# A change to a kernel

A Trainium2 kernel in raw Bass. Each change is traced through the code before it is run; then its result is given, and at the end why.

## The inputs

From the reference program:

~~~python
D_MODEL = 1024
BATCH = 1
SEQ = 256
DEPTH = 2
ROPE_THETA = 10000.0
NORM_EPS = 1e-6
QBLK = 128
NEG = -1e30
A_HEADS = 6
A_HEAD_DIM = 64
A_CONFIGS = ((128, 1), (512, 4), (2048, 16))
B_HEADS = 6
B_NOPE = 64
B_ROPE = 32
B_V = 64
B_Q_LORA = 384
B_KV_LORA = 128
C_HEADS = 4
C_QK = 32
C_V = 2 * C_QK
C_SUBLN_EPS = 1e-5
A_WIDTH = A_HEADS * A_HEAD_DIM
B_WIDTH = B_HEADS * B_V
C_WIDTH = C_HEADS * C_V
MIX_WIDTH = A_WIDTH + B_WIDTH + C_WIDTH
IN_SPLITS = (A_WIDTH, A_WIDTH, A_WIDTH,
             B_Q_LORA, B_KV_LORA, B_ROPE,
             C_HEADS * 2 * C_QK, C_HEADS * 2 * C_QK, C_WIDTH)
IN_COLS = int(sum(IN_SPLITS))
D_FF = 4 * D_MODEL
DEPTH_2 = 4
N_MIXERS = 3
N_RET = len(range(0, DEPTH_2, N_MIXERS))
N_CF = len(range(1, DEPTH_2, N_MIXERS))
N_SC = len(range(2, DEPTH_2, N_MIXERS))
RET_HEADS = 4
RET_DK = D_MODEL // RET_HEADS
RET_VDIM = 2 * D_MODEL
RET_DV = RET_VDIM // RET_HEADS
RET_CHUNK = 128
RET_IN = 2 * D_MODEL + 2 * RET_VDIM
ROPE_BASE = 10000.0
def setup_inputs(seed=0):
    out = dict(first_inputs(seed))
    for name, value in second_inputs(seed + 1).items():
        if name != "x":
            out[name + "_2"] = value
    return out
def setup_inputs(seed=0):
    import zlib
    import numpy as np
    out = dict(_drawn_inputs(seed))
    spreads = {}
    factors = {'mla_q_norm_g': 7.759,
     'mla_kv_norm_g': 3.167,
     'cf_b_pw1_2': 6.71,
     'cf_b_dw_2': 3.241,
     'cf_ln_b_2': 7.594,
     'cf_b_pw2_2': 4.181}
    for name, (base, spread) in spreads.items():
        noise = np.random.default_rng([zlib.crc32(name.encode()), seed]).standard_normal(out[name].shape)
        drawn = base * np.exp(spread * noise) if base else spread * noise
        out[name] = jnp.asarray(drawn.astype(out[name].dtype))
    for name, factor in factors.items():
        out[name] = (out[name] * factor).astype(out[name].dtype)
    return out
~~~

## The kernel

This version passes the check below. Parts that the changes do not touch are left out, as marked.

~~~python
from contextlib import ExitStack
import math
import concourse.bass as bass
from concourse import mybir
F32 = mybir.dt.float32
F32R = mybir.dt.float32r
I32 = mybir.dt.int32
ALU = mybir.AluOpType
ACT = mybir.ActivationFunctionType
AX = mybir.AxisListType
P = 128
D = 1024
S = 256
NT = S // P
KC = D // P
FF = 4 * D
DEPTH1, DEPTH2 = 2, 4
AH, AD = 6, 64
BH, BN, BR, BV = 6, 64, 32, 64
BQ, BKV = 384, 128
CH, CQ, CV = 4, 32, 64
# ... lines 22 to 35 left out
RING = 4
Z_LEN, TAP_SETS = 284, 8
Z_ACT = ((0, 0), (1, 0), (2, 1), (3, 1), (0, 2), (1, 3))
AHEAD = 3
TW = 2048
# ... lines 41 to 67 left out
ALL = "attn mlp1 mlpf mlp2 ret cf sc"
# ... lines 69 to 73 left out
        self.index = index
        self.tile0 = sum(TILES[k] for k, _ in SECTIONS[:index])
        self.tiles = TILES[self.kind]
    def slot(self, c):
        return (self.tile0 + c) % RING
# ... lines 79 to 82 left out
        self.sem = sem
        self.base = [sum(incs.get(k, 0) for k, _ in SECTIONS[:i]) for i in range(len(SECTIONS) + 1)]
    def at(self, sec, n):
        v = n + self.base[sec.index]
        return max(v, 0) if isinstance(v, int) else v
class Chain:
    def __init__(self, eng, sem):
        self.eng, self.sem, self.n = eng, sem, 0
# ... lines 91 to 97 left out
def build(nc, a, out):
    ctx = ExitStack()
    with ctx:
        def sb(name, shape, dt=F32):
            return ctx.enter_context(nc.sbuf_tensor(name, shape, dt))
        def sem(name):
            return ctx.enter_context(nc.semaphore(name))
        w_raw = sb("w_raw", [P, RING, TW])
        w_hi = sb("w_hi", [P, RING, TW], F32R)
        w_lo = sb("w_lo", [P, RING, TW], F32R)
        x = sb("x_res", [P, NT, D])
        xT = sb("xT", [P, KC, 2, S], F32R)
        xT_h, xT_l = xT[:, :, 0, :], xT[:, :, 1, :]
# ... lines 111 to 115 left out
        ident = sb("ident", [P, P])
        rope = sb("rope", [P, NT, 96])
        masks = sb("masks", [P, 2, 384])
# ... lines 119 to 121 left out
        lam_rows = sb("lam_rows", [P, DEPTH1, 4 * CQ])
        sub_g = sb("sub_g", [P, DEPTH1, CV])
        st = sb("st", [P, 120])
        pos_i = sb("pos_i", [P, NT], I32)
        z_even = sb("z_even", [P, 4, 2, Z_LEN])
        first_g = sb("first_g", [P, KC])
        ps = ctx.enter_context(nc.psum_tensor("ps", [P, 8, 512], F32))
# ... lines 129 to 137 left out
        tmp, tmp2 = region(15360, 1024), region(0, 1024)
        rows = region(11072, 1024)
        s_ang, s_n, s_r, s_inv = region(8000, NT, 128), region(8256, NT, 128), region(8512, NT, 128), region(8768, 128)
# ... lines 141 to 195 left out
        mhalf = sb("mhalf", [P, 8])
        raw_in = [sem(f"raw_in{i}") for i in range(RING)]
        hi_ready = [sem(f"hi_ready{i}") for i in range(RING)]
        lo_ready = [sem(f"lo_ready{i}") for i in range(RING)]
        used = [sem(f"used{i}") for i in range(RING)]
# ... lines 201 to 208 left out
        xT_ready = Stage(sem("xT_ready"), times(8, ALL))
        xT_hi = Stage(sem("xT_hi"), times(16, ALL))
# ... lines 211 to 273 left out
        conv_e = Stage(sem("conv_e"), {"cf": KC})
        conv_a = Stage(sem("conv_a"), {"cf": KC})
        conv_T = Stage(sem("conv_T"), {"cf": 3})
        silu_done = Stage(sem("silu_done"), {"cf": 4})
        bias_in = Stage(sem("bias_in"), {"cf": 16})
        hh_ready = Stage(sem("hh_ready"), {"cf": 4})
# ... lines 280 to 286 stand in the diff
        angle_ready, sin_ready, lam_sum, lam_exp = sem("angle_ready"), sem("sin_ready"), sem("lam_sum"), sem("lam_exp")
        halves_ready = sem("halves_ready")
        vec_step, pool_step, act_step = sem("vec_step"), sem("pool_step"), sem("act_step")
        stored = sem("stored")
        sections = [Section(i) for i in range(len(SECTIONS))]
        pairs = [(sections[i - 1] if i else None, sec) for i, sec in enumerate(sections)]
# ... lines 293 to 299 stand in the diff
        def norm_gain(sec, c):
            return first_g[:, c:c + 1] if sec.index == 0 else gain(*norm_of(sec), c)
        def before_cf(sec):
            return sec.index + 1 < len(sections) and sections[sec.index + 1].kind == "cf"
# ... lines 304 to 356 left out
        def row_load(name, src, n=D):
# ... lines 358 to 360 left out
        row_loads = [row_load("ln1", a["ln1_g"]), row_load("ln2", a["ln2_g"]),
# ... lines 362 to 366 left out
        def tiles_of(sec):
# ... lines 368 to 403 left out
            elif sec.kind == "sc":
                w = a["sc_w_in_2"][0].rearrange("(c p) n -> p c n", p=P)
                outs = list(down_tiles(a["sc_w_out_2"][0], D))
                for n in range(16):
                    if n in SC_OUT:
                        yield outs[SC_OUT.index(n)]
# ... lines 410 to 418 left out
        def _(sp):
            def load(sec, c, view):
                slot = sec.slot(c)
                sp.wait_ge(lo_ready[slot], sec.fill(c))
# ... lines 423 to 433 stand in the diff
                sp.dma_start(out[0, t * P:(t + 1) * P, :], x[:, t, :]).then_inc(stored, 16)
            sp.wait_ge(stored, 16 * NT)
        @block.tensor
        def _(pe):
            def tile_ready(sec, c):
                slot = sec.slot(c)
                pe.wait_ge(lo_ready[slot], sec.fill(c) + 1)
                return slot
            def three(dst, lh, ll, rh, rl, start, stop):
                pe.matmul(dst, lh, rh, start=start, stop=False)
                pe.matmul(dst, lh, rl, start=False, stop=False)
                return pe.matmul(dst, ll, rh, start=False, stop=stop)
            def keep_busy(bank, n):
                for _ in range(n):
# ... lines 448 to 454 stand in the diff
                        keep_busy(*((7, 2) if t == 0 else (1, 4)))
                    if sec.kind in ("cf", "sc"):
                        pe.wait_ge(xn_ready.sem, xn_ready.at(sec, t + 1))
# ... lines 458 to 464 stand in the diff
                return sec.kind in ("cf", "sc") or (prev is not None and prev.kind == "mlpf")
            def wide_part(sec, c, t, kc, n, wsl, bank, off, start, stop):
                slot = sec.slot(c)
# ... lines 468 to 474 stand in the diff
                        for kl in range(4):
                            if t == 0 and h == 1 and kl == 2 and prev is not None and not slow_feed(prev, sec):
                                feed_x(prev, sec, 1)
                            ins = wide_part(sec, h, t, 4 * h + kl, 512, slice(kl * 512, (kl + 1) * 512), t, 0,
                                            h == 0 and kl == 0, h == 1 and kl == 3)
                        if t == 1:
                            ins.then_inc(used[sec.slot(h)], 1)
                    if t == 0 and slow_feed(prev, sec):
                        feed_x(prev, sec, 1)
            def first_ups(prev, sec):
                for t in range(NT):
                    for j in range(2):
                        tile_ready(sec, j)
# ... lines 488 to 492 left out
                        if t == 1:
                            ins.then_inc(used[sec.slot(j)], 1)
# ... lines 495 to 506 left out
            def wide(sec, c, n, h, bank0):
# ... lines 508 to 514 left out
                ins.then_inc(used[slot], 1)
            def up(sec, bank, c, between=None):
# ... lines 517 to 524 left out
                ins.then_inc(used[slot], 1)
            def up_halves(sec, k, c, between=None):
# ... lines 527 to 539 left out
                ins.then_inc(used[slot], 1)
# ... lines 541 to 548 left out
            def down(sec, k, c, first=False):
# ... lines 550 to 555 left out
                ins.then_inc(used[slot], 1)
            def last_downs(sec, k, c, then, late=False):
# ... lines 558 to 561 left out
                for i, t, h in parts:
# ... lines 563 to 568 left out
                    if t == 1 and h == 1:
                        ins.then_inc(used[slot], 1)
# ... lines 571 to 594 left out
            def attn(prev, sec, then):
                first_group(prev, sec)
                def turn_rows():
                    pe.wait_ge(rows_in, 16 * len(row_loads))
# ... lines 599 to 802 left out
            def ret(prev, sec, then):
# ... lines 804 to 840 left out
                for h in range(RH):
                    for kt in range(2):
                        for c in range(2):
                            cq, ck = 2 * h + c, 8 + 2 * h + c
                            dst = ps[:, 4 + h, 0:S] if kt == 0 else ps[:, 4 + h, S:S + P]
# ... lines 846 to 876 left out
                ins.then_inc(used[slot], 1)
# ... lines 878 to 883 left out
            def cf(prev, sec, then):
# ... lines 885 to 923 left out
                pe.wait_ge(conv_a.sem, conv_a.at(sec, KC))
# ... lines 925 to 939 left out
            def sc(prev, sec, then):
# ... lines 941 to 955 left out
                down(sec, 0, SC_OUT[0], first=True)
                ups(2)
                ups(3)
# ... lines 959 to 967 stand in the diff
                        after = sections[sec.index + 1]
                        if done == slow_feed(sec, after):
                            feed_x(sec, after, 0)
                dict(attn=attn, mlp1=mlp, mlpf=mlp, mlp2=mlp, ret=ret, cf=cf, sc=sc)[sec.kind](prev, sec, then)
        @block.scalar
        def _(act):
            def prepare(sec, c):
                if sec.tile0 + c + AHEAD >= N_TILES:
                    return
                slot, fill = sec.slot(c + AHEAD), sec.fill(c + AHEAD)
# ... lines 978 to 983 stand in the diff
                slot, fill, part = sec.slot(c + AHEAD), sec.fill(c + AHEAD), slice(i * TW // 2, (i + 1) * TW // 2)
                if i == 0:
                    act.wait_ge(raw_in[slot], fill * 16 + 16)
                    act.wait_ge(used[slot], fill)
                    act.activation(w_hi[:, slot, part], w_raw[:, slot, part], ACT.Copy)
                else:
                    act.activation(w_hi[:, slot, part], w_raw[:, slot, part], ACT.Copy).then_inc(hi_ready[slot], 1)
            def load_row(sec):
                i = sec.layer
                src = (a["final_g"].rearrange("(a n) -> a n", a=1) if sec.kind == "mlpf"
                       else a["norm_g_2"][i, 3:4] if sec.kind == "mlp2" else a["norm_g_2"][i, 1:2])
                act.dma_start(row[:], src.to_broadcast([P, D])).then_inc(row_in.sem, 16)
            def sum_added(prev, t):
                if prev.kind in POST.split():
                    for h in range(2):
                        b = 2 * t + h
                        act.wait_ge(post_sq.sem, post_sq.at(prev, b - 1))
                        if prev.kind == "cf":
                            act.wait_ge(hh_ready.sem, hh_ready.at(prev, b + 1))
                            src = chh[:, t, h * 512:(h + 1) * 512]
                        elif b < 3:
                            act.wait_ge(acc_ready.sem, acc_ready.at(prev, b + 1))
                            src = ps[:, b, :]
                        else:
                            act.wait_ge(used[prev.slot(prev.tiles - 1)], prev.fill(prev.tiles - 1) + 1)
                            src = ps[:, b, :]
                        scale = r2[:, t:t + 1] if prev.kind == "mlp2" else 1.0
                        act.activation(two(junk)[:, h, :], src, ACT.Square, scale=scale, accum_out=pss[:, b:b + 1]).then_inc(post_sq.sem, 1)
# ... lines 1012 to 1014 left out
            def sum_x(prev, sec, t):
                if prev is not None:
                    act.wait_ge(x_half.sem, x_half.at(prev, 2 * t + 2))
                act.wait_ge(ss_ready.sem, ss_ready.at(sec, t))
                act.activation(junk, x[:, t, :], ACT.Square, accum_out=ss[:, t:t + 1]).then_inc(ss_ready.sem, 1)
# ... lines 1020 to 1027 stand in the diff
                    if t == 1 and sec is not None and sec.kind in ("cf", "sc"):
                        act.wait_ge(ss_ready.sem, ss_ready.at(sec, 1))
                    if prev is not None:
                        sum_added(prev, t)
                    if sec is None:
                        continue
# ... lines 1034 to 1039 stand in the diff
                    prepare(sec, -1)
# ... lines 1041 to 1049 stand in the diff
                if sec.kind not in ("attn", "mlp1"):
                    if prev is not None:
                        act.wait_ge(x_half.sem, x_half.at(prev, 4))
                    load_row(sec)
            def mlp(prev, sec):
                begin(prev, sec)
                for t in range(NT):
                    if t == 0:
                        act.wait_ge(wu_ready.sem, wu_ready.at(sec, 1))
                    else:
                        act.wait_ge(used[sec.slot(1)], sec.fill(1) + 1)
                    act.activation(relu[:, t, :], ps[:, t, :], ACT.Relu).then_inc(relu_done.sem, 1)
                    prepare(sec, t)
                for k in range(2):
                    act.wait_ge(uT_ready.sem, uT_ready.at(sec, k + 1))
                    act.activation(u_h[:, k, :, :].rearrange("p a b -> p (a b)"), ps[:, 4 + k, :], ACT.Copy).then_inc(feed_hi.sem, 1)
# ... lines 1066 to 1068 left out
                for k in range(2, STEPS):
                    act.wait_ge(used[sec.slot(2 * k - 2)], sec.fill(2 * k - 2) + 1)
                    act.wait_ge(sum_done.sem, sum_done.at(sec, k - 3))
                    act.activation(two(ulow[:, k % 2, :]), ps[:, up_bank(k):up_bank(k) + 2, S:2 * S], ACT.Copy).then_inc(low_sb.sem, 1)
                    prepare(sec, 2 * k - 1)
                    act.wait_ge(used[sec.slot(2 * k - 1)], sec.fill(2 * k - 1) + 1)
                    act.wait_ge(sq_done.sem, sq_done.at(sec, k + 1))
                    act.activation(u_h[:, k % 2, :, :].rearrange("p a b -> p (a b)"), sq[:, k % 2, :], ACT.Copy).then_inc(feed_hi.sem, 1)
                    prepare(sec, 2 * k)
            def evac(sec, g, n=512):
                tile = 2 * g + 3 if sec.kind == "attn" and g >= 3 else 2 * g + 1
                act.wait_ge(used[sec.slot(tile)], sec.fill(tile) + 1)
# ... lines 1081 to 1084 left out
                elif g < 8:
                    dst = rqk[:, 0, 512 * g:512 * g + 512] if g < 4 else rv[:, 0, 512 * (g - 4):512 * (g - 3)]
# ... lines 1087 to 1097 left out
            def attn(prev, sec):
# ... lines 1099 to 1116 left out
                for c in range(4):
                    act.wait_ge(lat_T.sem, lat_T.at(sec, c // 2 + 1))
                    act.activation(u_h[:, c // 2, c % 2, :], ps[:, 4 + c // 2, (c % 2) * S:(c % 2 + 1) * S], ACT.Copy,
                                   scale=gain("qn" if c < 3 else "kvn", sec.layer, c % 3)).then_inc(lat_hi.sem, 1)
# ... lines 1121 to 1124 left out
                for t in range(NT):
                    if t == 0:
                        act.wait_ge(uq_ready.sem, uq_ready.at(sec, 1))
                    else:
                        act.wait_ge(used[sec.slot(UQ)], sec.fill(UQ) + 1)
# ... lines 1130 to 1134 left out
                def block_out(m):
# ... lines 1136 to 1140 left out
                    act.activation(qkT[0:d, b % 2, :], ps[0:d, 4, :], ACT.Copy).then_inc(qkT_sb.sem, 1)
                for s in range(STAGES):
# ... lines 1143 to 1146 left out
                    if s == LATE - 1:
                        act.wait_ge(feed_T.sem, feed_T.at(sec, 1))
                        act.activation(u_h[:, 0, :, :].rearrange("p a b -> p (a b)"), ps[:, 4, :], ACT.Copy).then_inc(feed_hi.sem, 1)
                    m = map_at(s - 3)
                    if ends_set(m) and set_of(m) % 2:
# ... lines 1152 to 1155 left out
                        act.activation(pT[:, e % 3, :], ps[:, 6, 0:384], ACT.Copy).then_inc(pT_a.sem, 1)
# ... lines 1157 to 1166 left out
                    if m is not None and m >= C_MAPS and m % 2:
                        i = pv_of(set_of(m))
                        act.wait_ge(pv_ready.sem, pv_ready.at(sec, i + 1))
                        if i == CH + 5:
                            act.wait_ge(used[sec.slot(OUT_TILE)], sec.fill(OUT_TILE) + 1)
                        act.activation(pair_out(i)[0], ps[:, 7, 0:S], ACT.Copy).then_inc(feed_hi.sem, 1)
# ... lines 1173 to 1183 left out
            def ret(prev, sec):
# ... lines 1185 to 1199 left out
                for b in range(0, 8, 2):
# ... lines 1201 to 1203 left out
                    act.activation(rqkT[:, 2 * b:2 * b + 2, :].rearrange("p a b -> p (a b)"), ps[:, 4 + b % 4, :],
                                   ACT.Copy).then_inc(qk_a.sem, 1)
# ... lines 1206 to 1218 left out
                def high(k):
                    act.wait_ge(feed_T.sem, feed_T.at(sec, k + 1))
                    if k >= 2:
                        act.wait_ge(used[sec.slot(24 + k - 2)], sec.fill(24 + k - 2) + 1)
# ... lines 1223 to 1237 left out
            def cf(prev, sec):
                def conv_out(c):
                    act.wait_ge(conv_e.sem, conv_e.at(sec, c + 1))
                    act.activation(ccv[:, c, :], ps[:, c % 4, 0:S], ACT.Identity, bias=gain("bdw", 0, c)).then_inc(conv_a.sem, 1)
                begin(prev, sec)
                for t in range(NT):
                    if t == 0:
                        act.wait_ge(wu_ready.sem, wu_ready.at(sec, 1))
                    else:
                        act.wait_ge(used[sec.slot(1)], sec.fill(1) + 1)
                    act.activation(cwide[:, t, :], ps[:, t, :], ACT.Copy).then_inc(wu_sb.sem, 1)
                for j in range(4):
# ... lines 1250 to 1254 left out
                    else:
                        act.wait_ge(used[sec.slot(2 * j + 1)], sec.fill(2 * j + 1) + 1)
# ... lines 1257 to 1274 left out
                act.dma_start(cbias, a["cf_b_pw2_2"].to_broadcast([P, D])).then_inc(bias_in.sem, 16)
# ... lines 1276 to 1279 left out
                for k in range(4):
# ... lines 1281 to 1288 left out
                    if k >= 2:
                        act.wait_ge(used[sec.slot(8 + k - 2)], sec.fill(8 + k - 2) + 1)
                    act.activation(u_h[:, k % 2, :, :], csl[:, k % 2, :, :], ACT.Copy).then_inc(feed_hi.sem, 1)
                    if k >= 2:
                        prepare(sec, 7 + k)
            def sc(prev, sec):
                def high(k):
                    act.wait_ge(y_ready.sem, y_ready.at(sec, k + 1))
                    if k >= 2:
                        act.wait_ge(used[sec.slot(SC_OUT[k - 2])], sec.fill(SC_OUT[k - 2]) + 1)
                    act.activation(u_h[:, k % 2, :, :], sy[:, k % 2, :, :], ACT.Copy).then_inc(feed_hi.sem, 1)
                begin(prev, sec)
                for t in range(NT):
                    if t == 0:
                        act.wait_ge(wu_ready.sem, wu_ready.at(sec, 1))
                    else:
                        act.wait_ge(used[sec.slot(1)], sec.fill(1) + 1)
                    act.activation(swide[:, t, :], ps[:, t, :], ACT.Copy).then_inc(wu_sb.sem, 1)
                for n in range(15):
# ... lines 1308 to 1313 left out
                    if q < 2:
                        if n < 2:
                            act.wait_ge(uT_ready.sem, uT_ready.at(sec, n + 1))
                        else:
                            act.wait_ge(used[sec.slot(n)], sec.fill(n) + 1)
                        act.wait_ge(y_ready.sem, y_ready.at(sec, j - 1))
                        act.wait_ge(z_done.sem, z_done.at(sec, j - 1))
                        dst = (sgb, sgc)[q]
                        act.activation(dst[:, j % 2, :, :].rearrange("p a b -> p (a b)"), ps[:, 4 + (3 * j + q) % 4, :],
                                       ACT.Copy).then_inc(gates_sb.sem, 1)
                    if q == 0 and j > 0:
                        high(j - 1)
# ... lines 1326 to 1344 stand in the diff
        def rotate(eng, step, v, h, half, cos, sin, ra, rb):
            shape = [P, h, 2, half]
            v4 = v.rearrange("p h (a d) -> p h a d", a=2)
            ra4 = ra.rearrange("p (h a d) -> p h a d", h=h, a=2)
            rb4 = rb.rearrange("p (h a d) -> p h a d", h=h, a=2)
            eng.tensor_tensor(ra4, v4, cos.unsqueeze(1).unsqueeze(1).to_broadcast(shape), ALU.mult)
            step.link(eng.tensor_tensor(rb4, v4, sin.unsqueeze(1).unsqueeze(1).to_broadcast(shape), ALU.mult))
            eng.tensor_tensor(v4[:, :, 0, :], ra4[:, :, 0, :], rb4[:, :, 1, :], ALU.subtract)
            return eng.tensor_tensor(v4[:, :, 1, :], rb4[:, :, 0, :], ra4[:, :, 1, :], ALU.add)
        @block.gpsimd
        def _(pool):
            step = Chain(pool, pool_step)
            def rsqrt(dst, mid, src, n, scale, eps):
                step.link(pool.tensor_scalar(mid, src, scale, eps, ALU.mult, ALU.add))
                return pool.tensor_tensor(dst, mid, mhalf[:, 0:n], ALU.pow)
            def begin(prev, sec):
                for t in range(NT):
                    if prev is not None and prev.kind in POST.split():
                        pool.wait_ge(post_sum.sem, post_sum.at(prev, t + 1))
                        pool.tensor_tensor(prs[:, t:t + 1], pms[:, t:t + 1], mhalf[:, 0:1], ALU.pow).then_inc(post_rs.sem, 1)
# ... lines 1365 to 1392 left out
            def attn(sec):
# ... lines 1394 to 1396 left out
                pool.tensor_tensor(lrs, lms, mhalf[:, 0:4], ALU.pow).then_inc(lat_rs.sem, 1)
# ... lines 1398 to 1416 left out
                rsqrt(srs, sms, sss, 8, 1.0 / CV, SUB_EPS).then_inc(sub_rs.sem, 1)
# ... lines 1418 to 1426 left out
            step.link(pool.memset(mhalf[:], -0.5))
# ... lines 1428 to 1432 left out
        def _(vec):
            step = Chain(vec, vec_step)
            tt, ts, stt = vec.tensor_tensor, vec.tensor_scalar, vec.scalar_tensor_tensor
            def prepare(sec, c):
                if sec.tile0 + c + AHEAD < N_TILES:
# ... lines 1438 to 1443 stand in the diff
                    if i == 0:
                        vec.wait_ge(hi_ready[slot], sec.fill(c + AHEAD) + 1)
                        tt(w_lo[:, slot, part], w_raw[:, slot, part], w_hi[:, slot, part].bitcast(F32), ALU.subtract)
                    else:
                        tt(w_lo[:, slot, part], w_raw[:, slot, part], w_hi[:, slot, part].bitcast(F32), ALU.subtract).then_inc(lo_ready[slot], 1)
# ... lines 1449 to 1452 left out
            def add(prev, t):
                if t == 0 and prev.kind in POST.split() + ["mlpf"]:
                    vec.wait_ge(row_in.sem, row_in.at(prev, 16))
                part = (tmp, tmp2)[t]
                if prev.kind in ("mlp2", "ret", "sc"):
                    vec.wait_ge(post_sq.sem, post_sq.at(prev, 2 * t + 1))
                for h in range(2):
# ... lines 1460 to 1464 left out
                    else:
                        vec.wait_ge(used[prev.slot(prev.tiles - 1)], prev.fill(prev.tiles - 1) + 1)
                    if prev.kind == "attn":
                        tt(x[:, t, c], ps[:, b, :], x[:, t, c], ALU.add).then_inc(x_half.sem, 1)
                    elif prev.kind == "mlp1":
                        stt(x[:, t, c], ps[:, b, :], r2[:, t:t + 1], x[:, t, c], ALU.mult, ALU.add).then_inc(x_half.sem, 1)
                    elif prev.kind == "mlpf":
                        stt(x[:, t, c], ps[:, b, :], r2[:, t:t + 1], x[:, t, c], ALU.mult, ALU.add).then_inc(xf_half.sem, 1)
                    elif prev.kind == "cf":
                        tt(chh[:, t, c], ps[:, b, :], cbias[:, c], ALU.add).then_inc(hh_ready.sem, 1)
# ... lines 1475 to 1481 left out
                if prev.kind in POST.split():
# ... lines 1483 to 1486 left out
                    for h in range(2):
                        c = slice(h * 512, (h + 1) * 512)
                        stt(x[:, t, c], part[:, c], prs[:, t:t + 1], x[:, t, c], ALU.mult, ALU.add).then_inc(x_half.sem, 1)
                if prev.kind == "mlpf":
                    vec.wait_ge(xf_half.sem, xf_half.at(prev, 2 * t + 2))
                    vec.wait_ge(fin_rs.sem, fin_rs.at(prev, t + 1))
                    for h in range(2):
                        c = slice(h * 512, (h + 1) * 512)
                        stt(x[:, t, c], x[:, t, c], frs[:, t:t + 1], row[:, c], ALU.mult, ALU.mult).then_inc(x_half.sem, 1)
# ... lines 1496 to 1503 stand in the diff
                    if prev is not None:
                        add(prev, t)
                    if sec is None:
                        continue
                    if sec.kind in ("cf", "sc"):
                        vec.wait_ge(x_half.sem, x_half.at(prev, 2 * t + 2))
# ... lines 1510 to 1515 stand in the diff
                def low(k):
                    vec.wait_ge(feed_hi.sem, feed_hi.at(sec, k + 1))
                    src = ps[:, 4 + k, :] if k < 2 else sq[:, k % 2, :]
                    tt(u_l[:, k % 2, :, :].rearrange("p a b -> p (a b)"), src,
                       u_h[:, k % 2, :, :].rearrange("p a b -> p (a b)").bitcast(F32), ALU.subtract).then_inc(feed_lo.sem, 1)
                begin(prev, sec)
                for t in range(NT):
                    vec.wait_ge(relu_done.sem, relu_done.at(sec, t + 1))
                    stt(usq[:, t, :], ps[:, t, :], 0.0, relu[:, t, :], ALU.max, ALU.mult).then_inc(sq_done.sem, 1)
# ... lines 1525 to 1540 left out
                for k in range(2, STEPS):
                    vec.wait_ge(low_sb.sem, low_sb.at(sec, k - 1))
                    tt(two(uadd[:, k % 2, :]), ps[:, up_bank(k):up_bank(k) + 2, 0:S], two(ulow[:, k % 2, :]), ALU.add).then_inc(sum_done.sem, 1)
                    vec.wait_ge(sum_done.sem, sum_done.at(sec, k - 1))
                    vec.wait_ge(feed_lo.sem, feed_lo.at(sec, k - 1))
                    stt(sq[:, k % 2, :], uadd[:, k % 2, :], 0.0, uadd[:, k % 2, :], ALU.max, ALU.mult).then_inc(sq_done.sem, 1)
# ... lines 1547 to 1557 left out
            def angles():
                vec.wait_ge(pos_in, 16)
                vec.wait_ge(inv_in, 16)
# ... lines 1561 to 1567 left out
                src = s_ang
                for part in TWO_PI_PARTS:
                    step.link(stt(s_r, s_n, -part, src, ALU.mult, ALU.add))
                    src = s_r
                ts(s_r, s_r, -PI_BELOW, PI_BELOW, ALU.max, ALU.min).then_inc(angle_ready, 1)
                vec.wait_ge(lam_in, 32)
# ... lines 1574 to 1579 left out
            def finish_setup():
# ... lines 1581 to 1585 left out
                step.link(tt(neglam, le[:, :, 1], le[:, :, 0], ALU.subtract))
                for l in range(DEPTH1):
                    lam_init = 0.8 - 0.6 * math.exp(-0.3 * l)
                    ts(neglam[:, l:l + 1], neglam[:, l:l + 1], lam_init, None, ALU.subtract)
                    ins = ts(sub_g[:, l, :], sub_g[:, l, :], 1.0 - lam_init, None, ALU.mult)
                step.link(ins)
            def attn(prev, sec):
                c64, s64 = [rope[:, t, 0:32] for t in range(NT)], [rope[:, t, 32:64] for t in range(NT)]
                c32, s32 = [rope[:, t, 64:80] for t in range(NT)], [rope[:, t, 80:96] for t in range(NT)]
                def evac(p, n=512):
                    tile = 2 * p + 3 if p >= 3 else 2 * p + 1
                    vec.wait_ge(used[sec.slot(tile)], sec.fill(tile) + 1)
                    c = 512 * GROUPS[p]
# ... lines 1599 to 1605 stand in the diff
                vec.wait_ge(rstd_ready.sem, rstd_ready.at(sec, 2))
                evac(0)
                prepare(sec, 1)
                prepare(sec, 2)
                if sec.index == 0:
                    columns()
                prepare(sec, 3)
                if sec.index == 0:
                    angles()
                evac(1)
                if sec.index == 0:
# ... lines 1617 to 1619 left out
                vec.wait_ge(rope_in, 16)
# ... lines 1621 to 1625 left out
                for c in range(4):
                    vec.wait_ge(lat_hi.sem, lat_hi.at(sec, c // 2 * 2 + 2))
                    stt(u_l[:, c // 2, c % 2, :], ps[:, 4 + c // 2, (c % 2) * S:(c % 2 + 1) * S],
                        gain("qn" if c < 3 else "kvn", sec.layer, c % 3), u_h[:, c // 2, c % 2, :].bitcast(F32),
                        ALU.mult, ALU.subtract).then_inc(lat_lo.sem, 1)
# ... lines 1631 to 1643 left out
                for t in range(NT):
                    if t == 0:
                        vec.wait_ge(ukv_ready.sem, ukv_ready.at(sec, 1))
                    else:
                        vec.wait_ge(used[sec.slot(UKV)], sec.fill(UKV) + 1)
# ... lines 1649 to 1653 left out
                vec.wait_ge(masks_in, 16)
# ... lines 1655 to 1679 left out
                for s in range(STAGES):
# ... lines 1681 to 1683 left out
                    if s == LATE - 1:
                        vec.wait_ge(feed_hi.sem, feed_hi.at(sec, C_FED))
                        tt(u_l[:, 0, :, :].rearrange("p a b -> p (a b)"), ps[:, 4, :],
                           u_h[:, 0, :, :].rearrange("p a b -> p (a b)").bitcast(F32), ALU.subtract).then_inc(feed_lo.sem, 1)
# ... lines 1688 to 1703 left out
                    elif m is not None and m >= C_MAPS and m % 2:
# ... lines 1705 to 1707 left out
                        tt(lo, ps[:, 7, 0:S], hi.bitcast(F32), ALU.subtract).then_inc(feed_lo.sem, 1)
                    if s == 12:
# ... lines 1710 to 1712 left out
                        vec.tensor_reduce(sss, tmp[:, 0:512].rearrange("p (h d) -> p h d", d=CV), AX.X, ALU.add).then_inc(sub_ss.sem, 1)
# ... lines 1714 to 1741 left out
            def ret(prev, sec):
                def evac(g):
                    vec.wait_ge(used[sec.slot(2 * g + 1)], sec.fill(2 * g + 1) + 1)
                    dst = rqk[:, 1, 512 * g:512 * g + 512] if g < 4 else rv[:, 1, 512 * (g - 4):512 * (g - 3)]
# ... lines 1746 to 1792 left out
                for h in range(RH):
                    vec.wait_ge(ret_scores.sem, ret_scores.at(sec, h + 1))
                    tt(rST[:, h, :], ps[:, 4 + h, 0:384], rD[:, h, :], ALU.mult).then_inc(ret_decayed.sem, 1)
# ... lines 1796 to 1825 left out
            def cf(prev, sec):
# ... lines 1827 to 1831 left out
                def glu(j):
# ... lines 1833 to 1835 left out
                    else:
                        vec.wait_ge(used[sec.slot(2 * j)], sec.fill(2 * j) + 1)
# ... lines 1838 to 1866 left out
                for t in range(NT):
                    vec.wait_ge(gn_rs.sem, gn_rs.at(sec, t + 1))
                    stt(gshift[:, t:t + 1], mv[:, t:t + 1, 0], -1.0, grs[:, t:t + 1], ALU.mult, ALU.mult).then_inc(gn_shift.sem, 1)
                for k in range(4):
                    vec.wait_ge(feed_hi.sem, feed_hi.at(sec, k + 1))
                    tt(u_l[:, k % 2, :, :], csl[:, k % 2, :, :], u_h[:, k % 2, :, :].bitcast(F32), ALU.subtract).then_inc(feed_lo.sem, 1)
# ... lines 1873 to 1875 left out
            def sc(prev, sec):
                def low(k):
                    vec.wait_ge(feed_hi.sem, feed_hi.at(sec, k + 1))
                    tt(u_l[:, k % 2, :, :], sy[:, k % 2, :, :], u_h[:, k % 2, :, :].bitcast(F32), ALU.subtract).then_inc(feed_lo.sem, 1)
# ... lines 1880 to 1884 left out
                for j in range(4):
# ... lines 1886 to 1889 left out
                    vec.wait_ge(used[sec.slot(h)], sec.fill(h) + 1)
# ... lines 1891 to 1895 left out
                    for k in range(SCK):
                        for f in range(2):
                            c = 2 * j + f
                            src = sz[:, j % 2, f, k:k + S]
                            if k == 0:
                                ins = ts(scv[:, f, :], src, gain("wconv", k, c), None, ALU.mult)
                            else:
                                ins = stt(scv[:, f, :], src, gain("wconv", k, c), scv[:, f, :], ALU.mult, ALU.add)
                        step.link(ins)
                    vec.wait_ge(feed_lo.sem, feed_lo.at(sec, j - 1))
                    tt(sy[:, j % 2, :, :], scv[:, :, :], sgb[:, j % 2, :, :], ALU.mult).then_inc(y_ready.sem, 1)
                    prepare(sec, h)
                    if j == 1:
                        prepare(sec, 6)
                    if j == 3:
# ... lines 1911 to 1917 stand in the diff
CONSTANTS = ("c_ident", "c_rope", "c_masks", "c_invfreq", "c_decay")
NAMES = ("x", "w_in", "ln1_g", "mla_q_norm_g", "mla_w_uq", "mla_kv_norm_g", "mla_w_ukv", "diff_lambda", "diff_subln_g",
         "w_o", "ln2_g", "w_up", "w_down", "final_g", "positions_2", "norm_g_2", "ret_w_in_2", "ret_gn_g_2",
         "ret_w_out_2", "cf_w_pw1_2", "cf_b_pw1_2", "cf_w_dw_2", "cf_b_dw_2", "cf_ln_g_2", "cf_ln_b_2", "cf_w_pw2_2",
         "cf_b_pw2_2", "sc_w_in_2", "sc_w_conv_2", "sc_w_out_2", "mlp_w1_2", "mlp_w2_2")
def constants():
# ... lines 1924 to 1931 left out
    rope = np.concatenate([*tables(AD), *tables(CQ)], axis=1).reshape(NT, P, 96).transpose(1, 0, 2)
# ... lines 1933 to 1937 left out
    masks = np.stack([np.concatenate([m[:P, :P], m[P:, :]], axis=1) for m in (dil, cau)], axis=1)
# ... lines 1939 to 1959 left out
~~~

## The check

Each version is built for the chip and then run in the instruction-level simulator with its race detector on. The run must end, and the outputs must be finite and agree with the reference within bounds. A version can fail by a data race, a semaphore race, a deadlock, NaN or inf, wrong values, a read of memory that it has not written, or a refusal by the build. The simulator fills memory that was never written with NaN and refuses most reads of bytes that still belong to an earlier tile.

## Change 1, to the kernel above

~~~diff
--- before.py
+++ after.py
@@ -280,7 +280,8 @@
         gates_sb = Stage(sem("gates_sb"), {"sc": 8})
         z_done = Stage(sem("z_done"), {"sc": 4})
         y_ready = Stage(sem("y_ready"), {"sc": 4})
-        first_g_in = sem("first_g_in")
+        first_g_in, first_T, first_ready = sem("first_g_in"), sem("first_T"), sem("first_ready")
+        first_hi, first_lo = sem("first_hi"), sem("first_lo")
         x_in, ident_in, rope_in, masks_in = [sem(f"x_in{t}") for t in range(NT)], sem("ident_in"), sem("rope_in"), sem("masks_in")
         rows_in, pos_in, lam_in, inv_in = sem("rows_in"), sem("pos_in"), sem("lam_in"), sem("inv_in")
         rowsT, gains_ready = sem("rowsT"), sem("gains_ready")
@@ -293,7 +294,9 @@
         def gain(name, index, c):
             r = ROWS[name] + index
             return gcol[:, c, r:r + 1]
-        def xT_bank(c, t):
+        def xT_bank(sec, c, t):
+            if sec.index == 0 and t == 1:
+                return ps[:, 2 + c // 4, c % 4 * P:(c % 4 + 1) * P]
             return ps[:, 4 + c // 2, c % 2 * S + t * P:c % 2 * S + (t + 1) * P]
         def up_bank(k):
             return 6 - 2 * (k % 2)
@@ -423,11 +426,22 @@
                 n = view.shape[1] * view.shape[2]
                 dst = w_raw[:, slot, 0:n].rearrange("p (c n) -> p c n", c=view.shape[1])
                 sp.dma_start(dst, view).then_inc(raw_in[slot], 16)
-            for t in range(NT):
-                sp.dma_start(x[:, t, :], a["x"][0, t * P:(t + 1) * P, :]).then_inc(x_in[t], 16)
+            def load_constants():
+                for dst, src, s in (*row_loads,
+                                    (pos_i[:], a["positions_2"][0].rearrange("(t p) -> p t", p=P), pos_in),
+                                    (s_inv, a["c_invfreq"].to_broadcast([P, 128]), inv_in),
+                                    (lam_rows[:].rearrange("p l n -> p (l n)"), a["diff_lambda"].rearrange("(o l) a b -> o (l a b)", o=1).to_broadcast([P, DEPTH1 * 4 * CQ]), lam_in),
+                                    (sub_g[:].rearrange("p l n -> p (l n)"), a["diff_subln_g"].rearrange("(o l) n -> o (l n)", o=1).to_broadcast([P, DEPTH1 * CV]), lam_in),
+                                    (rope[:], a["c_rope"], rope_in), (masks[:], a["c_masks"], masks_in)):
+                    with nc.allow_non_contiguous_dma(reason="256 positions"):
+                        sp.dma_start(dst, src).then_inc(s, 16)
             for sec in sections:
                 for c, view in enumerate(tiles_of(sec)):
+                    if sec.index == 0 and c < NT:
+                        sp.dma_start(x[:, c, :], a["x"][0, c * P:(c + 1) * P, :]).then_inc(x_in[c], 16)
                     load(sec, c, view)
+                    if sec.index == 0 and c == AHEAD:
+                        load_constants()
             last = sections[-1]
             for t in range(NT):
                 sp.wait_ge(x_half.sem, x_half.at(last, 2 * t + 2))
@@ -448,7 +462,7 @@
                     pe.matmul(ps[:, bank, 0:S], ident[:], masks[:, 0, 0:S], start=True, stop=True)
             def feed_x(prev, sec, t):
                 src = xn if sec.kind in ("cf", "sc") else x
-                if t == 1:
+                if t == 1 and sec.index > 0:
                     pe.wait_ge(xT_lo.sem, xT_lo.at(sec, KC))
                 for h in range(2):
                     if sec.kind in ("cf", "sc") and h == 0:
@@ -458,7 +472,7 @@
                     elif prev is not None:
                         pe.wait_ge(x_half.sem, x_half.at(prev, 2 * t + h + 1))
                     for c in range(4 * h, 4 * h + 4):
-                        ins = pe.transpose(xT_bank(c, t), src[:, t, c * P:(c + 1) * P], ident[:])
+                        ins = pe.transpose(xT_bank(sec, c, t), src[:, t, c * P:(c + 1) * P], ident[:])
                         if c % 2:
                             ins.then_inc(xT_ready.sem, 1)
             def slow_feed(prev, sec):
@@ -468,7 +482,21 @@
                 pe.wait_ge(xT_lo.sem, xT_lo.at(sec, 8 * t + kc + 1))
                 return three(ps[:, bank, off:off + n], xT_h[:, kc, t * P:(t + 1) * P], xT_l[:, kc, t * P:(t + 1) * P],
                              w_hi[:, slot, wsl], w_lo[:, slot, wsl], start, stop)
+            def very_first_group(sec):
+                for h in range(2):
+                    for t in range(NT):
+                        for kl in range(4):
+                            if h == 0 and kl == 0:
+                                pe.wait_ge(first_lo, 1)
+                            elif h == 1 or kl == 2:
+                                tile_ready(sec, h)
+                            ins = wide_part(sec, h, t, 4 * h + kl, 512, slice(kl * 512, (kl + 1) * 512), t, 0,
+                                            h == 0 and kl == 0, h == 1 and kl == 3)
+                    ins.then_inc(used[sec.slot(h)], 1)
             def first_group(prev, sec):
+                if sec.index == 0:
+                    very_first_group(sec)
+                    return
                 for t in range(NT):
                     for h in range(2):
                         tile_ready(sec, h)
@@ -959,9 +987,13 @@
                 down(sec, 1, SC_OUT[1])
                 last_downs(sec, 2, SC_OUT[2], then, True)
             pe.wait_ge(ident_in, 16)
+            pe.wait_ge(first_g_in, 16)
+            pe.transpose(ps[:, 0, 0:KC], tmp[0:KC, 0:P], ident[0:KC, 0:KC]).then_inc(first_T, 1)
             for t in range(NT):
                 pe.wait_ge(x_in[t], 16)
                 feed_x(None, sections[0], t)
+            for _ in range(5):
+                pe.matmul(ps[:, 1, 0:P], ident[:], ident[:], start=True, stop=True)
             for prev, sec in pairs:
                 def then(done):
                     if sec.index + 1 < len(sections):
@@ -978,6 +1010,10 @@
                 act.wait_ge(raw_in[slot], fill * 16 + 16)
                 act.wait_ge(used[slot], fill)
                 act.activation(w_hi[:, slot, :], w_raw[:, slot, :], ACT.Copy).then_inc(hi_ready[slot], 1)
+            def prepare_first():
+                act.wait_ge(raw_in[0], 16)
+                act.activation(w_hi[:, 0, 0:TW // 2], w_raw[:, 0, 0:TW // 2], ACT.Copy).then_inc(first_hi, 1)
+                act.activation(w_hi[:, 0, TW // 2:TW], w_raw[:, 0, TW // 2:TW], ACT.Copy).then_inc(hi_ready[0], 1)
             def prepare_half(sec, c, i):
                 if sec.tile0 + c + AHEAD >= N_TILES:
                     return
@@ -1020,8 +1056,8 @@
             def feed_x(sec, t):
                 for c in range(KC):
                     if c % 2 == 0:
-                        act.wait_ge(xT_ready.sem, xT_ready.at(sec, 4 * t + c // 2 + 1))
-                    act.activation(xT_h[:, c, t * P:(t + 1) * P], xT_bank(c, t), ACT.Copy,
+                        act.wait_ge(xT_ready.sem, xT_ready.at(sec, 4 * t + (2 * (c // 4) + 2 if sec.index == 0 and t == 1 else c // 2 + 1)))
+                    act.activation(xT_h[:, c, t * P:(t + 1) * P], xT_bank(sec, c, t), ACT.Copy,
                                    scale=norm_gain(sec, c)).then_inc(xT_hi.sem, 1)
             def begin(prev, sec):
                 for t in range(NT):
@@ -1034,6 +1070,8 @@
                     if sec.kind in ("cf", "sc"):
                         sum_x(prev, sec, t)
                     feed_x(sec, t)
+                    if prev is None and t == 0:
+                        prepare_first()
                 if sec is None:
                     return
                 if prev is not None:
@@ -1041,9 +1079,8 @@
                     if sec.kind not in MLP.split():
                         prepare(sec, 0)
                 else:
-                    for c in range(-AHEAD, 1):
+                    for c in range(1 - AHEAD, 1):
                         prepare(sec, c)
-                    load_constants()
                 if sec.kind in ("attn", "ret"):
                     for t in range(NT):
                         sum_x(prev, sec, t)
@@ -1326,19 +1363,11 @@
                     if n == SC_UP[3] + 2:
                         prepare(sec, SC_OUT[1])
                         high(3)
-            def load_constants():
-                for dst, src, s in (*row_loads,
-                                    (pos_i[:], a["positions_2"][0].rearrange("(t p) -> p t", p=P), pos_in),
-                                    (s_inv, a["c_invfreq"].to_broadcast([P, 128]), inv_in),
-                                    (lam_rows[:].rearrange("p l n -> p (l n)"), a["diff_lambda"].rearrange("(o l) a b -> o (l a b)", o=1).to_broadcast([P, DEPTH1 * 4 * CQ]), lam_in),
-                                    (sub_g[:].rearrange("p l n -> p (l n)"), a["diff_subln_g"].rearrange("(o l) n -> o (l n)", o=1).to_broadcast([P, DEPTH1 * CV]), lam_in),
-                                    (rope[:], a["c_rope"], rope_in), (masks[:], a["c_masks"], masks_in)):
-                    with nc.allow_non_contiguous_dma(reason="256 positions"):
-                        act.dma_start(dst, src).then_inc(s, 16)
             act.dma_start(ident[:], a["c_ident"]).then_inc(ident_in, 16)
-            with nc.allow_non_contiguous_dma(reason="one gain per input column"):
-                act.dma_start(first_g[:], a["ln1_g"][0].rearrange("(c p) -> p c", p=P)).then_inc(first_g_in, 16)
-            act.wait_ge(first_g_in, 16)
+            act.dma_start(tmp[0:KC, 0:P], a["ln1_g"][0].rearrange("(c p) -> c p", p=P)).then_inc(first_g_in, 16)
+            act.wait_ge(pool_step, 1)
+            act.activation(st[:, 9:10], mhalf[:, 0:1], ACT.Copy)
+            act.wait_ge(first_ready, 1)
             for prev, sec in pairs:
                 dict(attn=attn, mlp1=mlp, mlpf=mlp, mlp2=mlp, ret=ret, cf=cf, sc=sc)[sec.kind](prev, sec)
             begin(sections[-1], None)
@@ -1438,6 +1467,11 @@
                     slot = sec.slot(c + AHEAD)
                     vec.wait_ge(hi_ready[slot], sec.fill(c + AHEAD) + 1)
                     tt(w_lo[:, slot, :], w_raw[:, slot, :], w_hi[:, slot, :].bitcast(F32), ALU.subtract).then_inc(lo_ready[slot], 1)
+            def prepare_first():
+                vec.wait_ge(first_hi, 1)
+                tt(w_lo[:, 0, 0:TW // 2], w_raw[:, 0, 0:TW // 2], w_hi[:, 0, 0:TW // 2].bitcast(F32), ALU.subtract).then_inc(first_lo, 1)
+                vec.wait_ge(hi_ready[0], 1)
+                tt(w_lo[:, 0, TW // 2:TW], w_raw[:, 0, TW // 2:TW], w_hi[:, 0, TW // 2:TW].bitcast(F32), ALU.subtract).then_inc(lo_ready[0], 1)
             def prepare_half(sec, c, i):
                 if sec.tile0 + c + AHEAD < N_TILES:
                     slot, part = sec.slot(c + AHEAD), slice(i * TW // 2, (i + 1) * TW // 2)
@@ -1496,8 +1530,8 @@
             def feed_x(sec, t):
                 for c in range(KC):
                     if c % 2 == 0:
-                        vec.wait_ge(xT_hi.sem, xT_hi.at(sec, 8 * t + c + 2))
-                    stt(xT_l[:, c, t * P:(t + 1) * P], xT_bank(c, t), norm_gain(sec, c),
+                        vec.wait_ge(xT_hi.sem, xT_hi.at(sec, 8 * t + (c // 4 * 4 + 4 if sec.index == 0 and t == 1 else c + 2)))
+                    stt(xT_l[:, c, t * P:(t + 1) * P], xT_bank(sec, c, t), norm_gain(sec, c),
                         xT_h[:, c, t * P:(t + 1) * P].bitcast(F32), ALU.mult, ALU.subtract).then_inc(xT_lo.sem, 1)
             def begin(prev, sec):
                 for t in range(NT):
@@ -1510,6 +1544,8 @@
                         vec.wait_ge(rstd_ready.sem, rstd_ready.at(sec, t + 1))
                         ts(xn[:, t, :], x[:, t, :], rstd[:, t:t + 1], None, ALU.mult).then_inc(xn_ready.sem, 1)
                     feed_x(sec, t)
+                    if prev is None and t == 0:
+                        prepare_first()
                 if sec is not None and prev is not None:
                     prepare(sec, -1)
             def mlp(prev, sec):
@@ -1599,7 +1635,7 @@
                     ts(pr[:, 1, c:c + n], ps[:, 2 * (p % 2) + 1, 0:n], rstd[:, 1:2], None, ALU.mult).then_inc(evac_v.sem, 1)
                 begin(prev, sec)
                 if sec.index == 0:
-                    for c in range(-AHEAD, 1):
+                    for c in range(1 - AHEAD, 1):
                         prepare(sec, c)
                 else:
                     prepare(sec, 0)
@@ -1911,7 +1947,9 @@
                         prepare(sec, 13)
                     low(j)
                 prepare(sec, 14)
-            vec.wait_ge(first_g_in, 16)
+            vec.wait_ge(first_T, 1)
+            vec.tensor_copy(first_g[:], ps[:, 0, 0:KC]).then_inc(first_ready, 1)
+            vec.wait_ge(first_ready, 1)
             for prev, sec in pairs:
                 dict(attn=attn, mlp1=mlp, mlpf=mlp, mlp2=mlp, ret=ret, cf=cf, sc=sc)[sec.kind](prev, sec)
             begin(sections[-1], None)
~~~

### Trace

1. The diff, in order.
   - Four semaphores are added: `first_T`, `first_ready`, `first_hi`, `first_lo`.
   - `xT_bank` takes `sec`. Section 0 with t=1 goes to banks 2 and 3.
   - SP interleaves x loads with weight loads and issues the constants after tile 3.
   - PE `feed_x` drops the `xT_lo` wait in section 0.
   - `very_first_group` runs h outer, t inner, on banks 0 and 1.
   - The PE prologue transposes gains from `tmp` into bank 0 and adds five matmuls into bank 1.
   - ACT and DVE each gain `prepare_first` for slot 0, and their `prepare` loops start at -2.
   - The waits in both `feed_x` functions change for section 0, t=1.
   - ACT loads gains into `tmp`, writes `st[:, 9:10]`, and waits on `first_ready`.
   - DVE copies bank 0 into `first_g`.

2. The gain path: who writes `first_g` before its first read? ACT's DMA fills `tmp[0:8, 0:128]` and raises `first_g_in` to 16. PE waits for `ident_in` and `first_g_in`, then transposes [8,128] with `ident[0:8, 0:8]` to [128,8] in bank 0, an fp32 output from fp32 inputs. DVE waits `first_T`, copies bank 0 to `first_g`, increments `first_ready`, and waits for it. ACT also waits `first_ready`. The Trainium skill's VectorE page warns that a statistic used as the next op's scalar can be stale without a semaphore; DVE's own wait on `first_ready` covers that.

3. Can `tmp` be clobbered while PE reads it? It occupies region elements 15360 to 16383. The constants SP now issues earlier go to `rows` (11072 to 12095), `s_inv` (8768 to 8895) and separate tensors. ACT and DVE do nothing in the region before `first_ready` or `first_T`, both of which follow the transpose. The opening Pool statements between the memset and `_(vec)` are left out. No printed writer touches these bytes early.

4. Do the startup waits form a cycle? ACT issues its two DMAs, then waits `pool_step >= 1`, raised by `step.link(pool.memset(mhalf[:], -0.5))`. It next needs `first_ready`, which needs DVE, which needs PE, which needs only those two DMAs. SP needs nothing before tile 4. The chain is acyclic. The small activation reads `mhalf` after the memset; any other use of `st` column 9 would be in left-out lines.

5. Transposes. For t=0, chunk pairs go to banks 4 to 7. ACT waits `xT_ready` 1 to 4 and DVE waits `xT_hi` 2, 4, 6, 8, so each bank changes engine after its pair is complete. For t=1, c=0..3 go to bank 2 and c=4..7 to bank 3. PE increments on odd c: 5, 6, 7, 8. Four chunks now share one bank, so would the old wait of 5 let ACT read during PE writes? The new expression gives 4+2=6 for c=0 and c=2, and 8 for c=4 and c=6. ACT starts bank 2 only after all four chunks are in.

6. DVE against ACT on bank 2: the wait is `8 + (c//4*4+4)`, which is 12 for c<4 and 16 for c≥4. ACT has finished four reads of bank 2 at 12 and all of bank 3 at 16. DVE may read bank 2 while ACT reads bank 3; these are different banks. The PSUM page makes same-bank read pairs a collision, and this staging avoids one.

7. The dropped PE wait: t=1 no longer writes banks 4 to 7, so it need not wait for DVE to drain t=0. Banks 2 and 3 have no earlier user. Later groups reuse them, but the last `wide_part` of `very_first_group` waits `xT_lo >= 8*1+7+1 = 16`. DVE has then read everything, and ACT before it. The later banks are released too.

8. Bank 0 and bank 1 reuse. Does the first matmul overwrite bank 0 while DVE copies it? PE waits `first_lo`, which DVE raises in `prepare_first`, after its own wait on `first_ready`. The copy is complete. The five bank 1 matmuls are PE only, read `ident`, have no reader, and the real group starts with `start=True`. Accumulation for t=0 and t=1 interleaves across separate banks, so neither start clears the other's bits.

9. Slot 0 halves. ACT waits `raw_in[0] >= 16`, writes columns 0 to 1023 with `first_hi`, then 1024 to 2047 with `hi_ready[0]`. DVE waits for each and writes the matching `w_lo`. PE for h=0 runs kl=0,1 on columns 0 to 1023 after `first_lo`; kl=2 calls `tile_ready(sec, 0)`, needing `lo_ready[0] >= 1`. For t=1 these are already met. For h=1 each kl waits `lo_ready[1] >= 1`, and slot 1 is raised by `prepare(sec, -2)`. Every read weight column has a covering wait.

10. Counts. `used` is raised once per h, on the last t=1 matmul, so `used[0]` and `used[1]` reach 1, as the evacuation's `fill + 1` expects. That matmul is after all bank 0 and bank 1 writes; the TensorE page says matmuls complete in program order. Prepares -2, -1, 0 cover tiles 1, 2, 3 and `prepare_first` covers tile 0, so `hi_ready` and `lo_ready` keep one increment per fill. `prepare` at c=1 targets tile 4, slot 0 and waits `used[0] >= 1`.

11. Order of `xT_lo` waits on PE: 1..4, then 9..12, then 5..8, then 13..16. DVE passes 8, then `prepare_first`, then 9 to 16. Could PE's wait for `first_lo` block DVE's second feed? No: all t=1 transposes are issued before the group. ACT's `prepare_first` needs only SP's tile 0 load, issued right after x tile 0. No cycle arises.

12. SP: at c=0 and c=1 the x tiles go first. Loads 0 to 3 wait `lo_ready >= 0`. Constants go at c=3, and tile 4 waits `lo_ready[0] >= 1`, after both DVE reads of `w_raw`. Their semaphores keep the same increments, and the old ACT call followed no wait that protected those destinations from a printed earlier writer. Moving it earlier exposes no printed conflict.

13. Nothing found fails. The riskiest new access is reading four transposes per bank in banks 2 and 3 beside PE writes; waits 6/8 and 12/16, with the final `xT_lo >= 16`, close it. Residual doubt sits in `st` column 9 and the left-out Pool startup. The version is forecast to pass.

Verdict before the run: it passes the check (chance of passing: 87 in 100).

### Result

The version passed the check.

## Why change 1 passed

A near version failed with a data race:

~~~text
PsumBankConflict: PSUM bank conflict (core 0): Activation READ(ps) and the earlier PE WRITE(ps) both use PSUM bank 2, partitions 0-31, and nothing orders them: the earlier instruction is PE instruction #13 and engine Activation is only synchronized with PE instructions through #11.
Prior Instruction I-727 :  PE Matmult out=[dt.float32@ps_set+1408:[[4096, 128], [1, 128]]] in=[dt.float32@ident_set:[[128, 128], [1, 128]], dt.float32@x_res_set+1408:[[2048, 128], [1, 128]]] start_tensor_calc=True stop_tensor_calc=True is_transpose=True tile_size=(128, 128) tile_position=(0, 0)  update:S[xT_ready]++1
[cut]
~~~

From that version to this one:

~~~diff
--- before.py
+++ after.py
@@ -1057,5 +1057,5 @@
                 for c in range(KC):
                     if c % 2 == 0:
-                        act.wait_ge(xT_ready.sem, xT_ready.at(sec, 4 * t + c // 2 + 1))
+                        act.wait_ge(xT_ready.sem, xT_ready.at(sec, 4 * t + (2 * (c // 4) + 2 if sec.index == 0 and t == 1 else c // 2 + 1)))
                     act.activation(xT_h[:, c, t * P:(t + 1) * P], xT_bank(sec, c, t), ACT.Copy,
                                    scale=norm_gain(sec, c)).then_inc(xT_hi.sem, 1)
@@ -1531,5 +1531,5 @@
                 for c in range(KC):
                     if c % 2 == 0:
-                        vec.wait_ge(xT_hi.sem, xT_hi.at(sec, 8 * t + c + 2))
+                        vec.wait_ge(xT_hi.sem, xT_hi.at(sec, 8 * t + (c // 4 * 4 + 4 if sec.index == 0 and t == 1 else c + 2)))
                     stt(xT_l[:, c, t * P:(t + 1) * P], xT_bank(sec, c, t), norm_gain(sec, c),
                         xT_h[:, c, t * P:(t + 1) * P].bitcast(F32), ALU.mult, ALU.subtract).then_inc(xT_lo.sem, 1)
~~~

The easiest place to break was the second token tile of section 0. `xT_bank` now packs four transposes into one bank: c=0..3 in bank 2 and c=4..7 in bank 3. PE still increments `xT_ready` on every odd c, so for t=1 it reaches 5 after c=1 and 6 after c=3.

In the near version ACT waited `4 * t + c // 2 + 1`, which is 5 at c=0. The message names the earlier writer: `ps_set+1408` is 1024+384, bank 2, columns 384 to 511, fed from `x_res_set+1408`, so t=1, c=3. It is PE #13, while ACT is synchronized only through #11, which counts to c=1. The ACT read is likely c=0; the message does not name it.

The rule is the message's own, and the PSUM page agrees: two engines on one bank and 32-partition quadrant must be ordered, even at different columns.

`2 * (c // 4) + 2` makes ACT wait 6 for bank 2 and 8 for bank 3, after the bank's last write. The DVE line waits 12 and 16, against 10, 12, 14 and 16 before, so all four ACT reads of a bank finish first. What the DVE line alone prevents was not run. PE returns to those banks only after `xT_lo` has reached 16.

On a chip. No chip run of this version is shown, and a pass in the simulator leaves that open.

The trace in hindsight. The forecast was right. Step 5 decided it: it asked whether the old wait of 5 let ACT read during PE writes, which is the near version's message, and step 6 did the same for DVE. Recounted, 6/8, 12/16 and the final `xT_lo` of 16 all hold.

Step 10 is loose: "That matmul is after all bank 0 and bank 1 writes" holds only for `used[1]`; the h=0 increment precedes the eight `wide_part` calls of h=1. The evacuation waits on tile 1 (`2*p+1` at p=0), so nothing breaks.

Step 4 rested on left-out lines for `Chain.link` and the use of `st` column 9, and step 3 on the left-out Pool opening. The pass settles those doubts for the simulator.

To carry over. When a change packs more transposes into one PSUM bank than before, and the writer does not wait for the readers between its writes there, recount each reading engine's wait so that it covers the last write of the whole bank, and a second reader's wait so that it covers the first reader's last read of that bank.
